# A change to a kernel

A Trainium2 kernel in raw Bass. Each change is traced through the code before it is run; then its result is given, and at the end why.

## The inputs

From the reference program:

~~~python
D_MODEL = 1024
BATCH = 1
SEQ = 512
DEPTH = 1
D_MIX = D_MODEL
HEAD_SIZE = 64
RWKV_DIM = D_MIX // 2
RWKV_HEADS = RWKV_DIM // HEAD_SIZE
POOL_DIM = D_MIX - RWKV_DIM
POOL_WINDOWS = (2, 4, 8, 16)
POOL_GROUPS = len(POOL_WINDOWS)
POOL_GROUP_DIM = POOL_DIM // POOL_GROUPS
DECAY_LORA = max(32, int(round(1.8 * D_MODEL ** 0.5 / 32)) * 32)
AAA_LORA = max(32, int(round(1.8 * D_MODEL ** 0.5 / 32)) * 32)
GATE_LORA = max(32, int(round(0.6 * D_MODEL ** 0.8 / 32)) * 32)
N_DIR = 2
RWKV_IN = 3 * RWKV_DIM + N_DIR * DECAY_LORA + N_DIR * AAA_LORA + GATE_LORA
D_IN = RWKV_IN + POOL_DIM
RWKV_SPLITS = (RWKV_DIM, 2 * RWKV_DIM, 3 * RWKV_DIM,
               3 * RWKV_DIM + N_DIR * DECAY_LORA,
               3 * RWKV_DIM + N_DIR * DECAY_LORA + N_DIR * AAA_LORA)
GN_EPS = 64e-5
RMS_EPS = 1e-5
N_KEYS = 128
N_EXPERTS = N_KEYS * N_KEYS
PEER_HEADS = 8
PEER_TOPK = 16
PEER_QDIM = 256
PEER_KHALF = PEER_QDIM // 2
PEER_BLOCK = 128
DEPTH_2 = 2
CHUNK = 64
def setup_inputs(seed=0):
    out = dict(first_inputs(seed))
    for name, value in second_inputs(seed + 1).items():
        if name != "x":
            out[name + "_2"] = value
    return out
def setup_inputs(seed=0):
    import zlib
    import numpy as np
    out = dict(_drawn_inputs(seed))
    spreads = {}
    factors = {'mem_norm_2': 8.0,
     'gla_gate_b_2': 3.506,
     'gla_out_norm_2': 13.565,
     'mem_qk_norm_2': 8.0,
     'conv_b_2': 2.848}
    for name, (base, spread) in spreads.items():
        noise = np.random.default_rng([zlib.crc32(name.encode()), seed]).standard_normal(out[name].shape)
        drawn = base * np.exp(spread * noise) if base else spread * noise
        out[name] = __import__('jax').numpy.asarray(drawn.astype(out[name].dtype))
    for name, factor in factors.items():
        out[name] = (out[name] * factor).astype(out[name].dtype)
    return out
~~~

## The kernel

This version passes the check below. Parts that the changes do not touch are left out, as marked.

~~~python
from contextlib import ExitStack
from itertools import islice
import concourse.bass as bass
from concourse import mybir
F32 = mybir.dt.float32
BF16 = mybir.dt.bfloat16
F16 = mybir.dt.float16
GATE_SCALE = 2.0 ** 15
U32 = mybir.dt.uint32
I32 = mybir.dt.int32
ALU = mybir.AluOpType
ACT = mybir.ActivationFunctionType
AX = mybir.AxisListType.X
P = 128
ALIGN = 256
S = 512
ST = S // P
D = 1024
DT = D // P
HEAD = 64
RW = 512
RT = RW // P
# ... lines 23 to 32 left out
TOPK = 16
# ... lines 34 to 125 left out
    for ins in (lambda: nc.vector.tensor_tensor(t, of, inv, ALU.mult),
                lambda: nc.vector.tensor_tensor(t, t, inv, ALU.mult),
                lambda: nc.vector.tensor_scalar(t, t, -0.5, 1.5, ALU.mult, ALU.add),
                lambda: nc.vector.tensor_tensor(inv, inv, t, ALU.mult)):
# ... lines 130 to 190 left out
    def products(self, pe, i, b, out, x_high, x_low, rows=lambda k: P, ready=None):
# ... lines 192 to 208 left out
class LateNorm:
# ... lines 210 to 241 left out
    def square(self, act, k):
# ... lines 243 to 251 left out
        before = self.total if k >= 2 else self.sq[:, 0, :]
# ... lines 253 to 306 left out
        for rows, ks, columns, source in self.sources[b][0]:
# ... lines 308 to 319 left out
def whole_piece(source, n, width):
    return [(slice(0, P), slice(0, n), slice(0, width), source)], n, width
def packed_columns(w, k0, k1, parts):
    loads, at = [], 0
    for t, first, n in parts:
        loads.append((slice(0, P), slice(0, k1 - k0), slice(at, at + n), w[t, :, k0:k1, first:first + n]))
# ... lines 326 to 328 left out
def packed_rows(w, t, part):
    loads = []
    for q, m in enumerate(((0, 1), (2,))[part]):
        here, at = slice(2 * q, 2 * q + 2), 0
        for of, first, n in packed_parts(m):
            loads.append((slice(at, at + n), here, slice(0, P), w[t, first:first + n, of:of + GH + 1:GH, :]))
            at += n
    if part:
        loads.append((slice(0, P), slice(2, 4), slice(0, P), w[t, :, 2 * GH:2 * GH + 2, :]))
# ... lines 338 to 347 left out
PLACE_OF = (0, 2, 4, 1, 3, 5)
# ... lines 349 to 355 left out
def residual_split(nc, c, name, stream, k_tiles, parts, high, low, begun=0, whole=None, rows=lambda k: P, late=None, following=None, ahead=0, store=None, shared=False):
# ... lines 357 to 360 left out
    with ExitStack() as ctx:
        stream.split_into(ctx, 4 if parts == 2 else 3)
        ps = [ctx.enter_context(nc.psum_tensor(f"{name}_ps{s}", [P, S], F32)) for s in range(banks)]
# ... lines 364 to 369 left out
        with nc.Block() as block:
# ... lines 371 to 401 left out
            if late or whole is not None:
                @block.scalar
                def _(act):
                    if whole is not None:
                        for k in range(k_tiles):
                            r = slice(0, rows(k))
                            nc.scalar.activation(high[r, k, :].bitcast(F32R), whole[r, k, :], ACT.Copy).then_inc(y_high, 1)
                    if late:
                        nc.scalar.preload_act_table_set("natural_log_exp_and_others")
                        for k in range(DT - 1):
                            act.wait_ge(added, k + 1)
                            late.square(act, k)
            @block.vector
            def _(dve):
                if late:
                    late.begin(dve)
                if whole is not None:
                    for b in range(begun):
                        stream.make_high(dve, b)
                    for k in range(k_tiles):
                        r = slice(0, rows(k))
# ... lines 423 to 429 left out
                for b, (tile, part) in enumerate(order):
# ... lines 431 to 434 left out
                    if part < parts - 1:
# ... lines 436 to 445 left out
            def _(pe):
                def passes(b, tile, k, k0):
                    r = slice(0, rows(k))
# ... lines 449 to 452 left out
                for part, (k0, k1) in enumerate(spans):
                    for k in range(k0, k1):
                        if whole is not None:
                            pe.wait_ge(y_low, k + 1)
                        for tile in range(2):
                            b = 2 * part + tile
# ... lines 459 to 463 left out
                for b, (tile, part) in enumerate(order):
                    if tile < 2:
                        continue
                    if part == 0 and tile >= banks:
                        pe.wait_ge(added, tile - banks + 1)
                    pe.wait_ge(stream.low_made, b + 1)
                    k0, k1 = spans[part]
# ... lines 471 to 477 left out
class DownPieces:
# ... lines 479 to 490 left out
    def load(self, sp, j):
        b, up = self.first + j, self.up
        tile, part = self.order[j]
        k0, k1 = self.spans[part]
# ... lines 495 to 506 left out
def feed_forward(nc, c, name, weights, down, late, conv, ff_high, ff_low, after=None, following=None, ahead=0, store=None):
# ... lines 508 to 512 left out
    with ExitStack() as ctx:
# ... lines 514 to 516 left out
        ps = [ctx.enter_context(nc.psum_tensor(f"{name}_ps{s}", [P, S], F32)) for s in range(slots)]
# ... lines 518 to 528 left out
        with nc.Block() as block:
# ... lines 530 to 547 left out
            def _(pe):
# ... lines 549 to 557 left out
                for j, (tile, part) in enumerate(down.order):
                    k0, k1 = down.spans[part]
                    if part == 0 and tile >= banks:
# ... lines 561 to 570 left out
            def _(act):
                late.square(act, DT - 1)
# ... lines 573 to 584 left out
                if after is not None:
                    nc.scalar.preload_act_table_set("natural_log_exp_and_others")
                    for k in range(DT - 1):
                        act.wait_ge(added, k + 1)
                        after.square(act, k)
            @block.vector
            def _(dve):
                def gate(pair, p):
                    dve.wait_ge(gated, pair + 1)
                    dve.wait_ge(ff_low_made, pair + 1)
                    nc.vector.tensor_tensor(ff[:, p, :], cv[:, 2 * p, :], cv[:, 2 * p + 1, :], ALU.mult).then_inc(multiplied, 1)
                    dve.wait_ge(multiplied, pair + 1 + pairs)
                    take_high(nc, tile3(ff_high, pair), ff[:, p, :]).then_inc(ff_split, 1)
# ... lines 598 to 627 left out
                for j, (tile, part) in enumerate(down.order):
                    if j + weights.SPLIT < down.total:
                        down.make_high(dve, j + weights.SPLIT)
                    if part < down.PARTS - 1:
# ... lines 632 to 641 left out
            def _(pool):
# ... lines 643 to 652 left out
                def take_ff_low(pair, p):
                    pool.wait_ge(ff_split, pair + 1)
                    pool.sem_inc(ff_met, 1)
                    take_low(nc, tile3(ff_low, pair), ff[:, p, :], tile3(ff_high, pair)).then_inc(ff_low_made, 1)
# ... lines 657 to 666 left out
def mixer_in(nc, c, x_t, w, p_t, o, room, keep, pool_w, inv_count, tanh_w, ups):
# ... lines 668 to 673 left out
    with late.room, ExitStack() as ctx:
# ... lines 675 to 680 left out
        ps = [ctx.enter_context(nc.psum_tensor(f"in_ps{s}", [P, S], F32)) for s in range(slots)]
# ... lines 682 to 698 left out
        with nc.Block() as block:
# ... lines 700 to 755 left out
            def _(act):
# ... lines 757 to 759 left out
                for k in range(DT):
# ... lines 761 to 763 left out
                    late.square(act, k)
# ... lines 765 to 849 left out
    def ends(self, instruction, name):
        assert self.names[self.next % len(self.names)] == name, (self.names[self.next % len(self.names)], name)
        self.next += 1
        return instruction.then_inc(self.sem, 1)
    def wait(self, engine, turn, name):
        engine.wait_ge(self.sem, turn * len(self.names) + self.names.index(name) + 1 + self.start)
# ... lines 856 to 858 left out
class ScanAhead:
    KINDS = ("Lt", "L", "zk", "qb", "qk")
    def __init__(self, nc, c, ctx, p_t, kk, lw, a, kd, roots):
# ... lines 862 to 869 left out
        self.q = [sb("q", [P, S])[:, :], c.y[:, 8, :]]
        self.mid = sb("mid", [P, ST])
        self.f = [sb(f"f{d}", [P, ST]) for d in range(2)]
        self.state = sb("state", [P, 2, P])
        self.roots = roots
        self.scaled = sem("key_scaled")
        self.upper, self.lower, self.unit = (sb(x, [P, HEAD]) for x in ("block_upper", "block_lower", "block_unit"))
        self.filled, self.made, self.met = sem("filled"), sem("constants_made"), sem("pool_wait_met")
        kinds = self.kinds = self.KINDS
        mats = ["Lt0", "Lt1", "L0", "L1", "zk0", "zk1", "qb0", "qb1", "qk0", "qk1"]
# ... lines 880 to 894 stand in the diff
        self.dve_s = [Steps(sem(f"vector_done{d}"), dve_names) for d in range(2)]
        self.act_s = [Steps(sem(f"scalar_done{d}"), act_names[d]) for d in range(2)]
        self.pool_s = [Steps(sem(f"pool_done{d}"), pool_names) for d in range(2)]
    def constants(self, pool):
        nc, c = self.nc, self.c
        nc.gpsimd.memset(self.restart[:, :], 1.0).then_inc(self.filled, 1)
        pool.wait_ge(self.filled, 1)
        nc.gpsimd.memset(self.restart[:, :].rearrange("p (c s) -> p c s", s=P)[:, :, 0:1], 0.0).then_inc(self.made, 1)
        nc.gpsimd.memset(self.f[1][:, :], 0.0).then_inc(self.made, 1)
        nc.gpsimd.memset(self.state[:, :, :], 0.0).then_inc(self.made, 1)
        made = 3
        for own, of_ in ((self.upper, c.upper), (self.lower, c.lower), (self.unit, c.ident)):
            for x in (slice(0, HEAD), slice(HEAD, P)):
# ... lines 908 to 913 left out
    def decay_pool(self, pool, d, m):
# ... lines 915 to 918 left out
        middle = slice(P // 2, P // 2 + 1)
        done, other = self.pool_s[d], self.before(d, m)
        self.dve_s[d].wait(pool, m, "g")
        if other[1] >= 0:
            self.pe_s[other[0]].wait(pool, other[1], "U")
# ... lines 924 to 935 left out
        here, there = (slice(0, ST - 1), slice(1, ST)) if d == 0 else (slice(1, ST), slice(0, ST - 1))
        last = slice(P - 1, P) if d == 0 else slice(0, 1)
        done.ends(nc.gpsimd.tensor_tensor(f[d][:, here], flat(chunks(gt)[:, here, last]), mid[:, there], ALU.add), "f")
        done.ends(nc.gpsimd.tensor_tensor(ez[:, :], gt, decay, ALU.subtract), "gz")
    def prepare_pool(self, pool, d, m):
        nc, q, bb, ek = self.nc, self.q[d], self.bb, self.ek
        act_s, pool_s = self.act_s[d], self.pool_s[d]
        act_s.wait(pool, m, "eq")
        pool.sem_inc(self.met, 1)
        pool_s.ends(nc.gpsimd.tensor_tensor(q, tile3(self.p_t, T_R + m), q, ALU.mult), "q")
        act_s.wait(pool, m, "ek")
# ... lines 947 to 953 left out
    def prepare_act(self, act, d, m, at):
        nc, gt, ez = self.nc, self.gt, self.ez
        act_s, pool_s = self.act_s[d], self.pool_s[d]
        if at == (2, 0):
            pool_s.wait(act, m, "gt")
            act_s.ends(nc.scalar.activation(self.q[d], gt, ACT.Exp, scale=-EXP_MINUS_HALF), "eq")
        if at == (2, 1):
            act_s.ends(nc.scalar.activation(self.ek[:, :], gt, ACT.Exp, scale=EXP_MINUS_HALF), "ek")
        if at == (3, 0):
            pool_s.wait(act, m, "gz")
            act_s.ends(nc.scalar.activation(ez[:, :], ez[:, :], ACT.Exp, scale=-EXP_MINUS_HALF), "ez")
            act_s.ends(nc.scalar.activation(self.f[d][:, :], self.f[d][:, :], ACT.Exp, scale=-EXP_MINUS_HALF), "f")
    def scale_key(self, m):
        self.nc.vector.tensor_tensor(tile3(self.kk, m), tile3(self.kk, m), self.roots[:, m, :], ALU.mult).then_inc(self.scaled, 1)
    def prepare_dve(self, dve, d, m, at):
        ez, other = self.ez, self.before(d, m)
        done = self.dve_s[d]
# ... lines 971 to 974 left out
        if at == (4, 0):
            self.act_s[d].wait(dve, m, "ez")
# ... lines 977 to 979 left out
def mixer_gates(nc, c, p_t, tanh_w, ups, kk, lw, a, kd, gate, bonus, ahead):
    with ExitStack() as ctx:
# ... lines 982 to 990 left out
        ps = ctx.enter_context(nc.psum_tensor("gates_ps", [P, 4, S], F32))
# ... lines 992 to 998 left out
        parts = (slice(0, 1), slice(1, 2), slice(2, RT))
        paired = [d * RT + m for m in range(RT) for d in range(2)]
        damped = sem("damped")
        with nc.Block() as block:
            @block.scalar
            def _(act):
                def square(m):
# ... lines 1006 to 1014 left out
                square(0)
                for at, n in enumerate(paired):
                    act.wait_ge(product, at + 1)
                    nc.scalar.activation(a[:, n, :], ps[:, at % 4, :], ACT.Sigmoid, bias=col(c, "a0", n)).then_inc(drained, 1)
                    if at + 1 < RT:
                        square(at + 1)
# ... lines 1021 to 1047 left out
            def _(pe):
# ... lines 1049 to 1051 left out
                def gate_tile(n):
                    pe.wait_ge(drained, n - 3)
                    m = n % RT
                    cols = slice(m * P, (m + 1) * P)
                    bank = ps[:, n % 4, :]
                    if n == first_gate:
                        pe.wait_ge(low_ready, 2)
                    nc.tensor.matmul(bank, gu[:, 0, cols], low[:, 0, :], start=True, stop=False)
                    nc.tensor.matmul(bank, gu[0:GATE - P, 1, cols], low[0:GATE - P, 1, :], start=False, stop=True).then_inc(product, 1)
                def pair_of_tiles(at):
# ... lines 1062 to 1064 left out
                    cols = slice(m * P, (m + 1) * P)
                    up, x = (au, p_t[:, T_AD, :]) if at < first_decay else (wu, tanh_w)
                    for d in range(2):
                        rows = slice(d * LORA, (d + 1) * LORA)
# ... lines 1069 to 1084 left out
            def _(dve):
# ... lines 1086 to 1094 left out
                def pair(m):
                    dve.wait_ge(key_made, 2 * m + 2)
                    nc.vector.tensor_tensor(ksum[:, m, :], kd[:, m, :], kd[:, RT + m, :], ALU.add).then_inc(pair_added, 1)
                    dve.wait_ge(pair_added, m + 1)
                    nc.vector.scalar_tensor_tensor(out=ksum[:, m, :], in0=ksum[:, m, :], scalar=col(c, "r_k", m), in1=p_t[:, T_R + m, :],
                                                   op0=ALU.mult, op1=ALU.mult).then_inc(pair_made, 1)
# ... lines 1101 to 1111 left out
                for m in range(RT):
                    key(RT + m)
                    key(m)
                    pair(m)
# ... lines 1116 to 1126 left out
                ahead.scale_key(0)
# ... lines 1128 to 1133 left out
def norm_and_out(nc, c, name, forward, backward, gate, bonus, y_high, y_low, w_out, late, following):
# ... lines 1135 to 1139 left out
    with ExitStack() as ctx:
# ... lines 1141 to 1150 left out
        ps = [ctx.enter_context(nc.psum_tensor(f"{name}_ps{s}", [P, S], F32)) for s in range(banks)]
# ... lines 1152 to 1157 left out
        with nc.Block() as block:
# ... lines 1159 to 1178 left out
            def _(pe):
# ... lines 1180 to 1189 left out
                def passes(b, k):
                    tile, part = order[b]
                    at = k - spans[part][0]
# ... lines 1193 to 1219 left out
                for b in range(2 * banks, pieces):
                    tile, part = order[b]
                    if part == 0:
                        pe.wait_ge(added, tile - banks + 1)
                    pe.wait_ge(stream.low_made, b + 1)
                    for k in range(*spans[part]):
# ... lines 1226 to 1228 left out
            def _(act):
                def square(m):
# ... lines 1231 to 1253 left out
                square(0)
                square(1)
# ... lines 1256 to 1258 left out
                for m in range(RT):
                    if m + 2 < RT:
                        square(m + 2)
# ... lines 1262 to 1264 left out
                for k in range(DT - 1):
                    act.wait_ge(added, k + 1)
                    late.square(act, k)
            @block.vector
            def _(dve):
# ... lines 1270 to 1317 left out
                for b in range(banks, pieces):
                    tile, part = order[b]
# ... lines 1320 to 1323 left out
                    if part == 0:
# ... lines 1325 to 1333 left out
def mixer_scan(nc, c, ahead, p_t, kk, lw, a, kd, o, back):
    pw = c.h[:, 0:2, :].rearrange("p a (c s) -> p (a c) s", s=P)
    square = c.h[:, 2:4, :].rearrange("p a (c s) -> p (a c) s", s=P)
    units = lambda x: x.rearrange("p a (c s) -> p (a c) s", s=P)
    zk_t = units(p_t[:, T_WD:T_WD + 2, :])
    with ExitStack() as ctx:
# ... lines 1340 to 1351 left out
        decayed = sb("decayed", [P, P])
        sa = sb("sa", [P, 2, 2, HEAD])
        inverse_t = sb("inverse_t", [P, 2 * ST, HEAD])
        ps = [ctx.enter_context(nc.psum_tensor(f"scan_ps{n}", [P, 4, P], F32)) for n in range(8)]
        kinds, s_met = ahead.kinds, ahead.met
        pe_s, dve_s, act_s, pool_s = ahead.pe_s, ahead.dve_s, ahead.act_s, ahead.pool_s
        pair = lambda x: x.rearrange("p c (a d) -> p c a d", a=2)
        chunk_at = lambda d, n: n if d == 0 else ST - 1 - n
        to = [{"zk": zk_t, "qb": qb_t[d], "qk": qk_t[d]} for d in range(2)]
        nothing = lambda at: None
# ... lines 1362 to 1368 stand in the diff
            return {"Lt": upper if d == 0 else lower, "L": other, "zk": first, "qb": with_self, "qk": with_self}[kind][:, :].unsqueeze(1)
        with nc.Block() as block:
            @block.gpsimd
            def _(pool):
                def front(d, m):
                    units_ = unit[:, :].unsqueeze(1).to_broadcast([P, 2 * ST, HEAD])
                    dve_s[d].wait(pool, m, "Lt1")
                    pool.sem_inc(s_met, 1)
                    pool_s[d].ends(nc.gpsimd.tensor_tensor(inverse_t[:, :, :], square[:, :, HEAD:P], units_, ALU.add), "Tt")
                    dve_s[d].wait(pool, m, "L1")
# ... lines 1379 to 1387 left out
            def _(act):
                def front(d, m, at):
                    if at == "begin":
                        pe_s[d].wait(act, m, "tr_z")
                        act_s[d].ends(nc.scalar.activation(rhs[d][:, :, 0:2, :], pair(ps[0][:, :, :]), ACT.Copy), "zn")
                        pe_s[d].wait(act, m, "tr_b")
                        act_s[d].ends(nc.scalar.activation(b_n[d][:, :, :], ps[1][:, :, :], ACT.Copy), "bn")
                    if at == 0:
                        pe_s[d].wait(act, m, "tr_k")
                        act_s[d].ends(nc.scalar.activation(k_n[d][:, :, :], ps[2][:, :, :], ACT.Copy), "kn")
                        if d == 0:
                            pe_s[d].wait(act, m, "tr_v")
                            act_s[d].ends(nc.scalar.activation(v_n[m % 2][:, :, :, :], pair(ps[3][:, :, :]), ACT.Copy), "vn")
                    if at == 2:
                        dve_s[d].wait(act, m, "L1")
                        for h in range(2):
                            act_s[d].ends(nc.scalar.activation(pw[second_half[d], ST * h:ST * h + ST, HEAD:P], ps[2 + h][second_half[d], :, HEAD:P], ACT.Copy), f"low{h}")
                    if at == "end":
                        pe_s[d].wait(act, m, "U")
                        act_s[d].ends(nc.scalar.activation(rhs[d][:, :, 2:4, :], pair(ps[2][:, :, :]), ACT.Copy), "U")
                def solve(d, m, beside):
                    for n in range(1, LEVELS):
                        for i in range(4):
                            pe_s[d].wait(act, m, f"E{n}{i}")
# ... lines 1412 to 1420 stand in the diff
                        beside(n)
                        pe_s[d].wait(act, m, f"out{n}")
                        t = chunk_at(d, n)
                        act_s[d].ends(nc.scalar.activation(tile3(back if d else o, m)[:, t * P:(t + 1) * P], ps[6 + n % 2][:, 0, :], ACT.Copy), f"out{n}")
                    beside("end")
                def turns(m, more):
                    solve(0, m, lambda at: ahead.prepare_act(act, 1, m, at))
                    steps(0, m, lambda at: front(1, m, at))
                    solve(1, m, (lambda at: ahead.prepare_act(act, 0, m + 1, at)) if more else nothing)
# ... lines 1430 to 1435 left out
            def _(dve):
                def front(d, m, at):
                    if at not in range(len(kinds)):
                        return
                    kind, done = kinds[at], dve_s[d]
                    pe_s[d].wait(dve, m, kind)
                    if kind in ("Lt", "L"):
                        block = mask_of(d, kind).to_broadcast([P, ST, HEAD])
                        for h in range(2):
                            own = square[:, ST * h:ST * h + ST, HEAD:P] if kind == "Lt" else pw[:, ST * h:ST * h + ST, 0:HEAD]
# ... lines 1446 to 1450 left out
                def solve(d, m, beside):
                    done = dve_s[d]
                    beside((0, 1))
                    for n in range(1, LEVELS):
                        for i in range(4):
                            mine = inverse_t[:, of_group(i), :]
                            pe_s[d].wait(dve, m, f"T{n}{i}")
                            done.ends(nc.vector.scalar_tensor_tensor(out=mine, in0=mine, scalar=2.0, in1=t_bank[i][:, 0:2, 0:HEAD], op0=ALU.mult, op1=ALU.add), f"T{n}{i}")
                            if i % 2:
                                beside((n, i // 2))
                    for h in range(2):
# ... lines 1462 to 1480 stand in the diff
                        else:
                            pe_s[d].wait(dve, m, f"sa_mm{n}")
                            done.ends(nc.vector.tensor_tensor(s_a, ps[4][:, 0, :].rearrange("p (a d) -> p a d", a=2), u, ALU.add), f"sa{n}")
                        beside(2 * n - 2)
                        if n == ST - 1:
                            break
                        step = f[d][:, t:t + 1]
                        now, new = state[:, n % 2, :], state[:, (n + 1) % 2, :]
                        if n == 0:
                            act_s[d].wait(dve, m, "f")
# ... lines 1491 to 1494 left out
                        pe_s[d].wait(dve, m, f"kv{n}")
                        for rows in (slice(0, HEAD), slice(HEAD, P)):
# ... lines 1497 to 1512 left out
            def _(pe):
# ... lines 1514 to 1516 left out
                def turned(d, m, n, x, source):
                    for t in range(ST):
                        ins = nc.tensor.transpose(ps[n][:, t, :], chunk(source, t), c.ident[:, :])
                    pe_s[d].ends(ins, f"tr_{x}")
                def matrices(d, m, n):
                    kind = kinds[n]
                    left, right = of[d][kind]
                    if n == 0:
                        act_s[d].wait(pe, m, "bn")
                    elif n == 1:
                        act_s[d].wait(pe, m, "vn" if d == 0 else "kn")
                    elif n == 2:
                        dve_s[d].wait(pe, m, "Lt1")
                    elif n == 3:
                        dve_s[d].wait(pe, m, "L1")
                        act_s[d].wait(pe, m, "low1")
                    else:
                        dve_s[d].wait(pe, m, "zk1")
                    for t in range(ST):
# ... lines 1536 to 1540 left out
                        if kind == "L":
                            for h in range(2):
                                ins = nc.tensor.matmul(ps[2 * n + h][second_half[d], t, HEAD:P], to_[half[h], second_half[d]], of_[half[h], first_half[d]], start=True, stop=True)
# ... lines 1544 to 1546 left out
                    pe_s[d].ends(ins, kind)
                def front(d, m, at):
                    if at == "ahead":
                        dve_s[d].wait(pe, m, "z")
# ... lines 1551 to 1559 left out
                    elif at == "end":
                        dve_s[d].wait(pe, m, "qb1")
# ... lines 1562 to 1565 left out
                        pe_s[d].ends(ins, "U")
                    else:
                        matrices(d, m, at - 1)
                def solve(d, m):
                    for n in range(1, LEVELS):
                        for i in range(4):
                            if n == 1:
                                pool_s[d].wait(pe, m, "less")
                                if i == 3:
                                    dve_s[d].wait(pe, m, "qk1")
                            else:
                                dve_s[d].wait(pe, m, f"T{n - 1}{i}")
                            for k in range(2):
                                u = 2 * i + k
                                for x in half:
                                    ins = nc.tensor.matmul(e_bank[i][x, k, 0:HEAD], inverse_t[x, u, :], pw[x, u, 0:HEAD], start=True, stop=True)
                            pe_s[d].ends(ins, f"E{n}{i}")
                        for i in range(4):
                            act_s[d].wait(pe, m, f"E{n}{i}")
                            if n == 1 and i == 0:
                                dve_s[d].wait(pe, m, "qk0")
                            if n == 1 and i == 3:
                                act_s[d].wait(pe, m, "U")
                            for k in range(2):
                                u = 2 * i + k
                                for x in half:
                                    ins = nc.tensor.matmul(t_bank[i][x, k, 0:HEAD], square[x, u, 0:HEAD], inverse_t[x, u, :], start=True, stop=True)
                            pe_s[d].ends(ins, f"T{n}{i}")
                    one, two_ = first_half[d], second_half[d]
                    for h in range(2):
                        dve_s[d].wait(pe, m, f"T{LEVELS - 1}{2 * h + 1}")
                        for t in range(ST):
# ... lines 1598 to 1615 stand in the diff
                    beside("begin")
                    for n in range(ST):
                        t = chunk_at(d, n)
                        if n:
                            dve_s[d].wait(pe, m, f"state{n - 1}")
                            pe_s[d].ends(nc.tensor.matmul(ps[4][:, 0, :], z_t[:, t, :], state[:, n % 2, :], start=True, stop=True), f"sa_mm{n}")
                            beside(2 * n - 1)
                        if n < ST - 1:
                            for h in range(2):
                                nc.tensor.matmul(ps[5][half[h], 0, half[h]], k_n[d][:, t, half[h]], v_n[m % 2][:, t, h, :], start=True, stop=False)
                            dve_s[d].wait(pe, m, f"sa{n}")
                            for h in range(2):
                                ins = nc.tensor.matmul(ps[5][half[h], 0, half[h]], b_n[d][:, t, half[h]], sa[:, n % 2, h, :], start=False, stop=True)
                            pe_s[d].ends(ins, f"kv{n}")
                        bank = ps[6 + n % 2]
                        if n >= 2:
                            act_s[d].wait(pe, m, f"out{n - 2}")
                        for h in range(2):
                            nc.tensor.matmul(bank[half[h], 0, :], v_n[m % 2][:, t, h, :], qk_t[d][:, ST * h + t, :], start=True, stop=False)
                        if n:
                            for h in range(2):
                                nc.tensor.matmul(bank[half[h], 0, :], state[:, n % 2, half[h]], chunk(q[d], t), start=False, stop=False)
                        if n == ST - 1:
                            dve_s[d].wait(pe, m, f"sa{n}")
                        for h in range(2):
                            ins = nc.tensor.matmul(bank[half[h], 0, :], sa[:, n % 2, h, :], qb_t[d][:, ST * h + t, :], start=False, stop=True)
                        pe_s[d].ends(ins, f"out{n}")
# ... lines 1643 to 1645 left out
                def turns(m, more):
                    solve(0, m)
                    steps(0, m, lambda at: front(1, m, at))
                    act_s[0].wait(pe, m, f"out{ST - 1}")
                    solve(1, m)
                    steps(1, m, (lambda at: front(0, m + 1, at)) if more else nothing)
                    act_s[1].wait(pe, m, f"out{ST - 1}")
# ... lines 1653 to 1657 left out
def peer_scores(nc, c, weights, late, keys_t, scores, topk, ahead):
# ... lines 1659 to 1661 left out
    with ExitStack() as ctx:
        keys = ctx.enter_context(nc.sbuf_tensor("wq_keys", [P, slots, KEYS], F32))
        q = ctx.enter_context(nc.sbuf_tensor("wq_q", [P, slots, S], F32))
        ps = [ctx.enter_context(nc.psum_tensor(f"wq_ps{s}", [P, S], F32)) for s in range(slots)]
# ... lines 1666 to 1674 left out
        with nc.Block() as block:
# ... lines 1676 to 1741 left out
            def _(act):
                nc.scalar.preload_act_table_set("natural_log_exp_and_others")
                late.square(act, DT - 1)
# ... lines 1745 to 1754 left out
class TopK:
    def __init__(self, nc, c, ctx, scores, idx, gate):
        half = 2 * HEADS
# ... lines 1758 to 1769 left out
        self.part = sb("part", [P, 2, HEADS, TOPK], U32)
# ... lines 1771 to 1793 left out
        rows = found.shape[1]
# ... lines 1795 to 1838 left out
    def numbers(self, dve, t, pause=lambda: None):
        nc, best, where, cand, pos, part, top = self.nc, self.best, self.where, self.cand, self.pos, self.part, self.top
        done = lambda ins: self.done(dve, ins)
# ... lines 1842 to 1845 left out
        both = best[:, :, :].rearrange("p (h a) k -> p h a k", a=2)
        nc.vector.tensor_copy(self.where_f[:, :, :], where[:, :, :])
        shape = [P, HEADS, TOPK, TOPK]
        square = lambda x: x[:, :, :].rearrange("p h (a b) -> p h a b", a=TOPK)
        done(nc.vector.tensor_tensor(square(cand), both[:, :, 0, :].unsqueeze(3).to_broadcast(shape),
# ... lines 1851 to 1853 left out
        nc.vector.tensor_scalar(part[:, 0, :, :], pos[:, :, :], 4, None, ALU.logical_shift_right)
        nc.vector.tensor_scalar(part[:, 1, :, :], pos[:, :, :], 15, None, ALU.bitwise_and)
# ... lines 1856 to 1859 left out
        done(nc.vector.tensor_copy(self.part_f[:, :, :, :], part[:, :, :, :]))
        keys_of = self.where_f[:, :, :].rearrange("p (h a) k -> p h a k", a=2)
        for a in range(2):
            done(nc.vector.tensor_tensor(square(cand), self.part_f[:, a, :, :].unsqueeze(3).to_broadcast(shape),
                                         self.ranks[:, :].unsqueeze(1).unsqueeze(1).to_broadcast(shape), ALU.is_equal))
            pause()
            done(nc.vector.tensor_tensor(square(cand), square(cand), keys_of[:, :, a, :].unsqueeze(2).to_broadcast(shape), ALU.mult))
            pause()
            done(nc.vector.tensor_reduce(self.number[:, a, :, :], square(cand), AX, ALU.add))
# ... lines 1869 to 1918 left out
            sem(f"key_{x}") for x in ("done", "copied", "rooted", "squared", "summed", "logged", "raised", "normed", "kept"))
# ... lines 1920 to 2068 left out
class FirstTable:
    HEAD = SLOTS - 1
# ... lines 2071 to 2132 left out
def experts_first(nc, c, u, table, act_d, g_d, topk, h_n, dots, second):
# ... lines 2134 to 2137 left out
    ahead = SLOTS - 1
    assert rest + BODY == KEYS and groups * group == P and U_TILES == topk.PAUSES
    with ExitStack() as ctx:
# ... lines 2141 to 2148 left out
        rows = [topk.scores[:, 0, n * 8:(n + 1) * 8, :].rearrange("p a k -> p (a k)") for n in range(2)]
# ... lines 2150 to 2157 left out
        part = [sb(f"part{n}", [P, P, 2], F16) for n in range(2)]
# ... lines 2159 to 2163 left out
        ps = [ctx.enter_context(nc.psum_tensor(f"eu_ps{n}", [P, 512], F32)) for n in range(2)]
# ... lines 2165 to 2190 left out
        with nc.Block() as block:
# ... lines 2192 to 2238 left out
            def _(dve):
# ... lines 2240 to 2256 left out
                def split_gates(q):
# ... lines 2258 to 2263 left out
                    nc.vector.tensor_copy(part[0][:, :, :], twice(left[:, :])).then_inc(split, 1)
                    dve.wait_ge(split, q * 4 + 2)
                    nc.vector.tensor_tensor(left[:, :], left[:, :], part[0][:, :, 0], ALU.subtract).then_inc(split, 1)
                    dve.wait_ge(split, q * 4 + 3)
                    nc.vector.tensor_copy(part[1][:, :, :], twice(left[:, :])).then_inc(split, 1)
# ... lines 2269 to 2428 left out
    ahead = SLOTS - 1
# ... lines 2430 to 2439 left out
        rows = sb("rows", [P, 4, D])
# ... lines 2441 to 2609 left out
def diff_attention(nc, c, qk, v, strips, lam, mem_k, mem_v, projection):
# ... lines 2611 to 2614 left out
    with ExitStack() as ctx:
# ... lines 2616 to 2630 left out
        ps = [[ctx.enter_context(nc.psum_tensor(f"da_ps{a}{b}", [P, S], F32)) for b in range(2)] for a in range(2)]
# ... lines 2632 to 2651 left out
        with nc.Block() as block:
# ... lines 2653 to 2665 left out
            def _(pe):
# ... lines 2667 to 2685 left out
                def add_values(i):
# ... lines 2687 to 2692 left out
                    mine = blocks(i)
# ... lines 2694 to 2711 left out
            def _(dve):
# ... lines 2713 to 2724 left out
                def second(i):
# ... lines 2726 to 2728 left out
                    mine = logits[:, i % logs, 1, 0:width(i)]
                    nc.vector.tensor_scalar(mine, mine, per[:, i % 2, 1:2], lam[:, 0:1], ALU.mult, ALU.mult).then_inc(second_made, 1)
# ... lines 2731 to 2766 left out
            def _(act):
                def raise_(i, j):
                    mine = logits[:, i % logs, j, 0:width(i)]
                    act.wait_ge(biased, 2 * i + j + 1)
                    nc.scalar.activation(mine, mine, ACT.Exp, scale=-1.0, bias=least[:, i % 2, j:j + 1], accum_out=sums[:, i % 2, j:j + 1]).then_inc(raised, 1)
# ... lines 2772 to 2777 left out
                def square(h):
# ... lines 2779 to 2801 left out
def memory_and_out(nc, c, name, q, k, v, r, stream, late, following, gain, kept_banks):
# ... lines 2803 to 2805 left out
    half = DT // 2
# ... lines 2807 to 2811 left out
    with ExitStack() as ctx:
# ... lines 2813 to 2824 left out
        ps = [ctx.enter_context(nc.psum_tensor(f"{name}_scores{h}", [P, S], F32)) for h in range(2)]
# ... lines 2826 to 2834 left out
        with nc.Block() as block:
# ... lines 2836 to 2905 left out
            def _(dve):
# ... lines 2907 to 2919 left out
                def weigh(j):
# ... lines 2921 to 2923 left out
                    mine = w[:, j % 2, :, :]
                    nc.vector.tensor_tensor(mine, mine, sums[:, j % 2, :].unsqueeze(2).to_broadcast([P, 2, MEM]), ALU.mult).then_inc(weighed, 1)
# ... lines 2926 to 2966 left out
            def _(pe):
# ... lines 2968 to 2995 left out
                def passes(tile, at):
                    part, kk = at // half, at % half
# ... lines 2998 to 3029 left out
                for tile in range(banks, DT):
                    pe.wait_ge(added, tile - banks + 1)
                    for part in range(2):
                        pe.wait_ge(stream.low_made, at_piece[tile, part] + 1)
# ... lines 3034 to 3044 left out
def project_diff(nc, c, a, stream, begun, qk, v, strips, lam):
# ... lines 3046 to 3048 left out
    half = DT // 2
    with ExitStack() as ctx:
# ... lines 3051 to 3063 left out
        gain, head_gain, pair = small[:, 0:DT], small[:, 8:11], small[:, 11:13]
# ... lines 3065 to 3069 left out
        ps = [ctx.enter_context(nc.psum_tensor(f"qkv_ps{n}", [P, S], F32)) for n in range(ring)]
# ... lines 3071 to 3083 left out
        with nc.Block() as block:
# ... lines 3085 to 3109 left out
            def _(act):
# ... lines 3111 to 3142 left out
                nc.scalar.activation(pair, other[:, 0:2], ACT.Exp).then_inc(lam_raised, 1)
# ... lines 3144 to 3156 left out
            def _(dve):
# ... lines 3158 to 3189 left out
                for n in range(2):
                    nc.vector.tensor_tensor(pair[:, n:n + 1], col(c, "lambda", 2 * n), col(c, "lambda", 2 * n + 1), ALU.mult).then_inc(multiplied, 1)
# ... lines 3192 to 3235 left out
            def _(pe):
# ... lines 3237 to 3279 left out
                nc.tensor.matmul(other[:, 0:2], c.ones[:, :], pair, start=True, stop=True).then_inc(lam_summed, 1)
# ... lines 3281 to 3313 left out
class GlaEnd:
# ... lines 3315 to 3318 left out
    def square(self, act, h, a):
        _, rows, _ = out_place(h, a)
# ... lines 3321 to 3331 left out
        tile, rows, _ = out_place(h, a)
# ... lines 3333 to 3335 left out
def gla_attention(nc, c, columns, qk, v, r, log_a, output_gates, late, projection, gain, kept_banks):
    chunks = S // GC
    steps = chunks - 1
    half = DT // 2
    with ExitStack() as ctx:
# ... lines 3341 to 3374 left out
        def kv_at(n):
            bank, half = kv_place[n]
# ... lines 3377 to 3387 left out
        with nc.Block() as block:
# ... lines 3389 to 3419 left out
            def _(dve):
# ... lines 3421 to 3449 left out
                def keep_scores(h):
                    mine = scores[:, h % 2, :, :]
# ... lines 3452 to 3456 left out
                    nc.vector.copy_predicated(mine, spread(mask_past), ps_past[:, :, :]).then_inc(past_kept, 1)
# ... lines 3458 to 3460 left out
                    nc.vector.copy_predicated(mine, spread(mask_future), ps_future[:, :, :]).then_inc(future_kept, 1)
# ... lines 3462 to 3519 left out
            def _(act):
# ... lines 3521 to 3553 left out
                for s in range(GH + 1):
# ... lines 3555 to 3559 left out
                    if s == GH - 1:
                        nc.scalar.preload_act_table(ACT.Silu)
                        for first, last in ((0, PACKED - 1), (PACKED - 1, PACKED)):
                            act.wait_ge(gates_kept, last)
                            for n in range(first, last):
                                mine = r[PLACE_OF[n]]
                                nc.scalar.activation(mine, mine, ACT.Silu).then_inc(swished, 1)
# ... lines 3567 to 3570 left out
            def _(pe):
# ... lines 3572 to 3603 left out
                def output(h, a):
# ... lines 3605 to 3607 left out
                    bank = out_bank(h, a)
# ... lines 3609 to 3663 left out
def build(nc, a, out):
    with ExitStack() as ctx:
# ... lines 3666 to 3687 left out
        for layer in range(2):
            with ExitStack() as weights_room:
# ... lines 3690 to 3695 left out
                else:
                    sum_room = weights_room.enter_context(ExitStack())
                    with nc.sbuf_tensor("at1_mem_q", [P, 2, S], F32) as mem_q, nc.sbuf_tensor("at1_r", [P, GH, S], F32) as r, \
                            nc.sbuf_tensor("gla_gain", [P, 4, 2], F32) as gain, ExitStack() as tail_room:
# ... lines 3700 to 3719 left out
def mixed_onto_residual(nc, c, name, stream, k_tiles, rows=lambda k: P, late=None, following=None, shared=False):
# ... lines 3721 to 3725 left out
def mixer(nc, c, a):
    with ExitStack() as ctx:
# ... lines 3728 to 3737 left out
        with ExitStack() as inner:
            kk, lw, decay_a, kd = (inner.enter_context(nc.sbuf_tensor(f"mix_{n}", [P, t, S], F32))
# ... lines 3740 to 3776 left out
        half = DT // 2
# ... lines 3778 to 3790 left out
        half = DT // 2
# ... lines 3792 to 3802 left out
def project_gla(nc, c, a, stream, begun, late, output_gates, qk, v, spare, mem_q, log_a):
    lag, ring = 4, 5
    half = DT // 2
# ... lines 3806 to 3814 left out
    with ExitStack() as ctx:
# ... lines 3816 to 3826 left out
        ps = [ctx.enter_context(nc.psum_tensor(f"glav_ps{n}", [P, S], F32)) for n in range(ring)]
# ... lines 3828 to 3836 left out
        with nc.Block() as block:
# ... lines 3838 to 3890 left out
            def _(dve):
                def keep(u):
                    kind, n = kinds[u]
                    dve.wait_ge(stream.used, pieces_of[u][-1] + 1)
                    bank, inv = ps[u % ring], late.inv
                    if kind == "gl":
                        nc.vector.tensor_tensor(low_rank[:, :], bank[0:16, :], inv[0:16, :], ALU.mult).then_inc(kept, 1)
                    elif kind == "mq":
                        nc.vector.tensor_tensor(mem_q[:, n, :], bank[:, :], inv[:, :], ALU.mult).then_inc(kept, 1)
# ... lines 3900 to 4099 left out
    half = BUCKETS // 2
# ... lines 4101 to 4118 left out
~~~

## The check

Each version is built for the chip and then run in the instruction-level simulator with its race detector on. The run must end, and the outputs must be finite and agree with the reference within bounds. A version can fail by a data race, a semaphore race, a deadlock, NaN or inf, wrong values, a read of memory that it has not written, or a refusal by the build. The simulator fills memory that was never written with NaN and refuses most reads of bytes that still belong to an earlier tile.

## Change 1, to the kernel above

~~~diff
--- before.py
+++ after.py
@@ -880,15 +880,15 @@
         levels = []
         for n in range(1, LEVELS):
             levels += [f"{x}{n}{i}" for x in "ET" for i in range(4)]
-        solved = ["C0", "Y0", "C1", "Y1", "X0", "X1"]
+        solved = ["C0", "Y0", "C1", "Y1a", "Y1b", "X0", "X1a", "X1b"]
         tail = list(kinds) + ["U"] + levels + solved + ["z_t"]
         for n in range(ST):
             tail += (["sa_mm%d" % n] if n else []) + (["kv%d" % n] if n < ST - 1 else []) + ["out%d" % n]
         pe_names = [["tr_z", "tr_b", "tr_k"] + (["tr_v"] if d == 0 else []) + tail for d in range(2)]
-        dve_names = ["g", "z"] + mats + [x for x in levels if x[0] == "T"] + ["C0", "C1", "X0", "X1"]
+        dve_names = ["g", "z"] + mats + [x for x in levels if x[0] == "T"] + ["C0", "C1", "Y1b", "X1b"]
         for n in range(ST):
             dve_names += [f"sa{n}"] + ([] if n else ["z_t"]) + ([f"decayed{n}", f"state{n}"] if n < ST - 1 else [])
-        tail = ["low0", "low1", "U"] + [x for x in levels if x[0] == "E"] + ["Y0", "Y1"] + ["out%d" % n for n in range(ST)]
+        tail = ["low0", "low1", "U"] + [x for x in levels if x[0] == "E"] + ["Y0", "Y1a", "X0", "X1a"] + ["out%d" % n for n in range(ST)]
         act_names = [["eq", "ek", "ez", "f", "zn", "bn", "kn"] + (["vn"] if d == 0 else []) + tail for d in range(2)]
         pool_names = ["e", "gt", "middle", "f", "gz", "q", "ka", "kb", "bb", "Tt", "less"]
         self.pe_s = [Steps(sem(f"products_done{d}"), pe_names[d]) for d in range(2)]
@@ -1362,7 +1362,7 @@
         half = [slice(0, HEAD), slice(HEAD, P)]
         first_half, second_half = (half[0], half[1]), (half[1], half[0])
         e_bank, t_bank = (ps[3], ps[4], ps[5], ps[1]), (ps[0], ps[6], ps[7], ps[2])
-        c_bank, y_bank = (ps[3], ps[1]), (ps[0], ps[2])
+        c_bank, y_bank = (ps[3], ps[1]), (ps[0], ps[2], ps[7])
         of_group = lambda i: slice(2 * i, 2 * i + 2)
         def mask_of(d, kind):
             first, other, with_self = (c.upper, lower, c.upper_eq) if d == 0 else (c.lower, upper, c.lower_eq)
@@ -1412,9 +1412,10 @@
                             act_s[d].ends(nc.scalar.activation(square[:, of_group(i), 0:HEAD], e_bank[i][:, 0:2, 0:HEAD], ACT.Copy), f"E{n}{i}")
                             if i % 2:
                                 beside((n - 1, i // 2))
-                    for h in range(2):
-                        pe_s[d].wait(act, m, f"Y{h}")
-                        act_s[d].ends(nc.scalar.activation(rhs[d][:, :, h:4:2, :], pair(y_bank[h][:, :, :]), ACT.Copy), f"Y{h}")
+                    for name, rows in (("Y", first_half[d]), ("X", second_half[d])):
+                        for h, ts, part in ((0, slice(0, ST), "0"), (1, slice(0, 2), "1a")):
+                            pe_s[d].wait(act, m, name + part)
+                            act_s[d].ends(nc.scalar.activation(rhs[d][rows, ts, h:4:2, :], pair(y_bank[h][rows, ts, :]), ACT.Copy), name + part)
                 def steps(d, m, beside):
                     beside("begin")
                     for n in range(ST):
@@ -1462,19 +1463,19 @@
                         mine = first_half[d]
                         pe_s[d].wait(dve, m, f"C{h}")
                         done.ends(nc.vector.tensor_copy(square[mine, ST * h:ST * h + ST, HEAD:P], c_bank[h][mine, :, 0:HEAD]), f"C{h}")
-                    if d == 0 and m + 1 < RT:
-                        ahead.scale_key(m + 1)
-                    for h in range(2):
-                        mine = rhs[d][second_half[d], :, h:4:2, :]
-                        pe_s[d].wait(dve, m, f"X{h}")
-                        done.ends(nc.vector.tensor_tensor(mine, pair(c_bank[h][second_half[d], :, :]), mine, ALU.add), f"X{h}")
+                    for name, rows in (("Y1b", first_half[d]), ("X1b", second_half[d])):
+                        pe_s[d].wait(dve, m, name)
+                        done.ends(nc.vector.tensor_copy(rhs[d][rows, 2:ST, 1:4:2, :], pair(y_bank[2][rows, 2:ST, :])), name)
+                        if name == "Y1b" and d == 0 and m + 1 < RT:
+                            ahead.scale_key(m + 1)
                 def steps(d, m, beside):
                     done = dve_s[d]
                     for n in range(ST):
                         t = chunk_at(d, n)
                         s_a, u = sa[:, n % 2, :, :], rhs[d][:, t, 2:4, :]
                         if n == 0:
-                            done.wait(dve, m, "X1")
+                            done.wait(dve, m, "X1b")
+                            act_s[d].wait(dve, m, "X1a")
                             done.ends(nc.vector.tensor_copy(s_a, u), "sa0")
                             pe_s[d].wait(dve, m, "z_t")
                             done.ends(nc.vector.tensor_copy(z_t[:, :, :], ps[4][:, :, :]), "z_t")
@@ -1598,18 +1599,27 @@
                             ins = nc.tensor.matmul(c_bank[h][one, t, 0:HEAD], pw[two_, ST * h + t, HEAD:P], inverse_t[two_, ST * h + t, :], start=True, stop=True)
                         pe_s[d].ends(ins, f"C{h}")
                         for t in range(ST):
-                            for x in range(2):
-                                ins = nc.tensor.matmul(y_bank[h][half[x], t, :], inverse_t[half[x], ST * h + t, :], rhs[d][half[x], t, h:4:2, :], start=True, stop=True)
-                        pe_s[d].ends(ins, f"Y{h}")
-                    for h in range(2):
-                        dve_s[d].wait(pe, m, f"C{h}")
-                        act_s[d].wait(pe, m, f"Y{h}")
-                        for t in range(ST):
-                            ins = nc.tensor.matmul(c_bank[h][two_, t, :], square[one, ST * h + t, HEAD:P], rhs[d][one, t, h:4:2, :], start=True, stop=True)
-                        pe_s[d].ends(ins, f"X{h}")
+                            bank, opens = y_bank[2 if h and t >= 2 else h], t == 0 or (h == 1 and t == 2)
+                            for x in (one, two_):
+                                ins = nc.tensor.matmul(bank[x, t, :], inverse_t[x, ST * h + t, :], rhs[d][x, t, h:4:2, :], start=(x == one or opens), stop=(x == one))
+                            if h and t == 1:
+                                pe_s[d].ends(ins, "Y1a")
+                        pe_s[d].ends(ins, "Y1b" if h else "Y0")
+                    for h, ts, part in ((0, (0, 1, 2, 3), "0"), (1, (0, 1), "1a"), (1, (2, 3), "1b")):
+                        if part != "1b":
+                            dve_s[d].wait(pe, m, f"C{h}")
+                            act_s[d].wait(pe, m, "Y" + part)
+                        else:
+                            dve_s[d].wait(pe, m, "Y1b")
+                        for t in ts:
+                            ins = nc.tensor.matmul(y_bank[2 if part == "1b" else h][two_, t, :], square[one, ST * h + t, HEAD:P], rhs[d][one, t, h:4:2, :],
+                                                   start=False, stop=(t == ts[-1]))
+                        pe_s[d].ends(ins, "X" + part)
                 def steps(d, m, beside):
+                    act_s[d].wait(pe, m, "X0")
                     beside("ahead")
-                    dve_s[d].wait(pe, m, "X1")
+                    act_s[d].wait(pe, m, "X1a")
+                    dve_s[d].wait(pe, m, "X1b")
                     for t in range(ST):
                         ins = nc.tensor.transpose(ps[4][:, t, :], rhs[d][:, t, 0:2, :].rearrange("p a d -> p (a d)"), c.ident[:, :])
                     pe_s[d].ends(ins, "z_t")
~~~

### Trace

1. The diff, hunk by hunk.
 - Name lists: PE `solved` becomes `C0 Y0 C1 Y1a Y1b X0 X1a X1b`. The DVE tail becomes `C0 C1 Y1b X1b`. The ACT list gains `Y0 Y1a X0 X1a` after the E names.
 - `y_bank` gains `ps[7]` as a third bank.
 - ACT `solve`: four copies into `rhs[d]`, from `ps[0]` and `ps[2]`, by half of the rows.
 - DVE `solve`: the X adds go. Two copies from `ps[7]` come in, and `scale_key` moves between them.
 - DVE `steps`: the wait `X1` becomes `X1b` plus an ACT wait `X1a`.
 - PE `solve`: Y leaves the second half open, and X accumulates onto it in the Y banks instead of `c_bank`.
 - PE `steps`: a wait `X0` before `beside("ahead")`, and waits `X1a` and `X1b` after it.

2. Name order. `ends` asserts that calls follow the list. PE: h=0 gives `C0`, then four t, then `Y0`. h=1 gives `C1`, `Y1a` inside the loop at t=1, and `Y1b` after t=3. The tuple loop then gives `X0`, `X1a`, `X1b`. This equals the list. ACT: the outer loop over `Y`, `X` with parts `0`, `1a` gives Y0, Y1a, X0, X1a. DVE: C0, C1, Y1b, X1b. All match, and `wait` takes its length and index from the same lists. A hidden line that still named `Y1` or `X1` would raise an error, but no printed line does.

3. Does accumulation start properly? Take d=0: `one` is partitions 0-63 and `two_` is 64-127. h=0, bank `ps[0]`: at t=0 both halves have start=True. At t=1, `one` has start=True and `two_` has start=False. The Trainium skill's PSUM page says a first matmul clears bits over the whole bank, but only on the 32-partition quadrants it writes. So `one`'s repeated starts clear quadrants 0-1 and leave quadrants 2-3 alone. In quadrants 2-3, t=0 clears all columns and sets 0-127. Columns 128-511 are clear, so t=1..3 with start=False overwrite and set their bits. X then adds at t=0..3.

4. The same for h=1. t=0 opens `ps[2]`, t=1 overwrites columns 128-255. t=2 picks `ps[7]` and opens it, since `h == 1 and t == 2`, and t=3 overwrites columns 384-511. X1a covers t=0,1 in `ps[2]`, X1b covers t=2,3 in `ps[7]`: the same columns as Y. For d=1 the halves swap and the quadrants stay disjoint. No stale value from the T level or from an earlier output is added, because each bank has its opening matmul in `two_`.

5. Is the value the same? Before, X was `c_bank[two_] + rhs[two_]`, with `rhs[two_]` holding the copied Y. Now Y in `two_` stays in PSUM and `square[one] x rhs[one]` adds onto it. The operands are unchanged: `square[one, ..., HEAD:P]` as lhsT, `rhs[one, t, h:4:2, :]` as rhs. The sums agree up to rounding.

6. When is `ps[7]` free? It is `t_bank[2]`. Its last T reader is DVE `T{LEVELS-1}2`. Before h=1, PE waits for `T{LEVELS-1}3`, which DVE counts later. As an output bank it is used by n=1 and n=3, and `act_s[...].wait(pe, m, f"out{ST - 1}")` stands before the next solve. Within the same direction, out1 writes `ps[7]` after PE has passed the `X1b` wait, so DVE has finished reading. The first Y into `ps[0]` follows `T..1`, so T0's read is done. `ps[2]`, which is `t_bank[3]`, is covered by T3.

7. Bank collisions. ACT Y0 reads `ps[0][one]` while PE goes on to C1 in `ps[1]` and Y in `ps[2]` and `ps[7]`. PE X0 writes `ps[0][two_]` only after ACT `Y0`. ACT Y1a reads `ps[2][one]` while PE writes `ps[7]` or `ps[0]`; X1a waits for ACT `Y1a`. DVE Y1b reads `ps[7][one]`; X1b waits for DVE `Y1b`. ACT X0 and X1a and DVE X1b each wait for their PE name, and PE next writes elsewhere. Row tiles: Y in `two_` uses row group `two_` and X uses row group `one` into the same quadrants, but the ACT or DVE wait implies that Y completed.

8. `rhs` hazards. Y0's copy overwrites `rhs[one, :, 0::2]` after PE `Y0`, which was its reader. Y1a overwrites t=0,1 of the odd entries after PE `Y1a`; Y of t=2,3 reads other bytes, which DVE overwrites after `Y1b`. X0 reads what ACT Y0 wrote, X1a what ACT Y1a wrote, X1b what DVE Y1b wrote, each behind its own wait. The `two_` rows are overwritten after X; the last PE reader of them was Y. ACT X0 and DVE X1b touch interleaved but different entries.

9. Readers after solve. DVE `sa0` reads `rhs[:, t, 2:4, :]`, with t=0 or 3. It waits for own `X1b` and ACT `X1a`, and the latter counts Y0, Y1a and X0 too. Later `u` reads follow on the same engine. PE `z_t` transposes wait for `X1a` and `X1b`. Everything written is covered.

10. What does `beside("ahead")` overwrite before `X1a` is waited for? Its body is left out. Before the change it ran with `X1` unread in `ps[1]` (`c_bank[1]`), so a passing version could not have put `tr_b` there. ACT reads `tr_z` from `ps[0]`, `tr_b` from `ps[1]`, `tr_k` from `ps[2]`, and the PE list has them in that order. So only `tr_z` into `ps[0]` fits, and the new wait on ACT `X0` covers exactly that bank. Were `tr_k` in it, `ps[2]` would be exposed, but the enforced order puts `tr_b` first.

11. `front` inside `steps` writes banks 0-3 after `X1a`, so `ps[2]` is drained. `c_bank` now carries only C: `ps[3]` and `ps[1]` are read by DVE before X, so PE is past that by the `C{h}` waits.

12. Cycles. PE X0 needs DVE C0 and ACT Y0; both need only earlier PE names. X1a needs C1 and Y1a. X1b needs DVE Y1b, which follows C1. ACT X0 and X1a need PE X0 and X1a, with no need of steps. DVE X1b follows `scale_key`, which has no wait printed. No loop forms.

13. `scale_key(m + 1)` still runs once for d=0, on DVE, later by one copy; its semaphore count is unchanged. Its consumers are not between.

14. Legality. `pair` on `[64, 2, 128]` gives `[64, 2, 2, 64]`; `rhs[rows, 2:ST, 1:4:2, :]` has the same shape. ACT and DVE may read PSUM, and each has one PSUM input. Matmul outputs are 128 fp32 columns in one bank. Slice comparison `x == one` works, since `one` and `two_` differ.

15. Weighing. The riskiest access is the early transpose into `ps[0]` while ACT may still be reading X0; `act_s[d].wait(pe, m, "X0")` closes it. The next is the open accumulation across halves, closed by `opens` per bank and by disjoint quadrants. What remains is hidden text, in the "ahead" body and in any use of old names. The forecast is that the version passes.

Verdict before the run: it passes the check (chance of passing: 87 in 100).

### Result

The version passed the check. It also gave the right result on a Trainium2 chip.

## Why change 1 passed

A near version failed with a data race:

~~~text
PsumBankConflict: PSUM bank conflict (core 0): Activation READ(scan_ps2) and the earlier PE WRITE(scan_ps2) both use PSUM bank 2, partitions 0-31, and nothing orders them: the earlier instruction is PE instruction #840 and engine Activation is only synchronized with PE instructions through #837.
Prior Instruction I-3347 :  PE Matmult out=[dt.float32@scan_ps2_set+384:[[512, 64], [1, 128]]] in=[dt.float32@scan_rhs0_set+832:[[1024, 64], [128, 2], [1, 64]], dt.float32@scan_inverse_t_set+448:[[512, 64], [1, 64]]] start_tensor_calc=True stop_tensor_calc=True tile_size=(64, 64) tile_position=(0, 0) 
[cut]
~~~

From that version to this one:

~~~diff
--- before.py
+++ after.py
@@ -1363,5 +1363,5 @@
         first_half, second_half = (half[0], half[1]), (half[1], half[0])
         e_bank, t_bank = (ps[3], ps[4], ps[5], ps[1]), (ps[0], ps[6], ps[7], ps[2])
-        c_bank, y_bank = (ps[3], ps[1]), (ps[0], ps[2])
+        c_bank, y_bank = (ps[3], ps[1]), (ps[0], ps[2], ps[7])
         of_group = lambda i: slice(2 * i, 2 * i + 2)
         def mask_of(d, kind):
@@ -1466,5 +1466,5 @@
                     for name, rows in (("Y1b", first_half[d]), ("X1b", second_half[d])):
                         pe_s[d].wait(dve, m, name)
-                        done.ends(nc.vector.tensor_copy(rhs[d][rows, 2:ST, 1:4:2, :], pair(y_bank[1][rows, 2:ST, :])), name)
+                        done.ends(nc.vector.tensor_copy(rhs[d][rows, 2:ST, 1:4:2, :], pair(y_bank[2][rows, 2:ST, :])), name)
                         if name == "Y1b" and d == 0 and m + 1 < RT:
                             ahead.scale_key(m + 1)
@@ -1600,6 +1600,7 @@
                         pe_s[d].ends(ins, f"C{h}")
                         for t in range(ST):
+                            bank, opens = y_bank[2 if h and t >= 2 else h], t == 0 or (h == 1 and t == 2)
                             for x in (one, two_):
-                                ins = nc.tensor.matmul(y_bank[h][x, t, :], inverse_t[x, ST * h + t, :], rhs[d][x, t, h:4:2, :], start=(x == one or t == 0), stop=(x == one))
+                                ins = nc.tensor.matmul(bank[x, t, :], inverse_t[x, ST * h + t, :], rhs[d][x, t, h:4:2, :], start=(x == one or opens), stop=(x == one))
                             if h and t == 1:
                                 pe_s[d].ends(ins, "Y1a")
@@ -1612,5 +1613,6 @@
                             dve_s[d].wait(pe, m, "Y1b")
                         for t in ts:
-                            ins = nc.tensor.matmul(y_bank[h][two_, t, :], square[one, ST * h + t, HEAD:P], rhs[d][one, t, h:4:2, :], start=False, stop=(t == ST - 1))
+                            ins = nc.tensor.matmul(y_bank[2 if part == "1b" else h][two_, t, :], square[one, ST * h + t, HEAD:P], rhs[d][one, t, h:4:2, :],
+                                                   start=False, stop=(t == ts[-1]))
                         pe_s[d].ends(ins, "X" + part)
                 def steps(d, m, beside):
~~~

The easiest place to break is the split of h=1. ACT drains t=0,1 after `Y1a` while PE goes on with t=2,3. That is safe only because `bank, opens = y_bank[2 if h and t >= 2 else h], ...` sends t=2,3 to `ps[7]`. ACT's read of `ps[2]` then meets no later PE write there until `X1a`, which PE issues after `act_s[d].wait(pe, m, "Y" + part)`.

The near version kept t=2,3 in `y_bank[h]`, that is `ps[2]`. Its message shows this: PE writes `scan_ps2_set+384`, the columns of t=3, from `scan_inverse_t_set+448` (unit 7, h=1, t=3), while an Activation read of `scan_ps2` is synchronized only through PE #837 and the write is #840. Counting back from #840 (t=3 in `one`), #837 is the t=1 matmul in `two_`, which ends `Y1a`, so the reader is the `Y1a` copy. The columns differ, but bank 2 and partitions 0-31 are shared. The rule is on the skill's PSUM page, and the message enforces it: two engines must be ordered per bank and quadrant, not per address.

The new bank also needs its own opening matmul in `two_`; `opens` is true at `h == 1 and t == 2`, so t=3 finds its bits clear and overwrites, and the `X1b` matmuls add to fresh sums.

The trace in hindsight. The forecast was right. Step 7 decided it: ACT reads `ps[2]` while PE writes `ps[7]`; steps 3 and 4 closed the accumulation. Step 8 holds: `h:4:2` with h=1 picks entries 1 and 3, ACT X0 writes entries 0 and 2 of every t, and DVE X1b writes entries 1 and 3 at t=2,3 only. Against ACT X1a, which step 8 does not compare with X1b, the difference is in t, not in interleaving. Step 10 says that the "ahead" body is left out, but its first line, the wait for `z`, is printed; from the rest it inferred that only `tr_z` runs there. The pass shows that what runs there meets no conflict in the simulator, and the chip run gave the right result; neither shows which transposes it holds.

To carry over. When a drain of a PSUM tile is split so that it starts before the matmuls end, check that the remaining matmuls write another bank or quadrant than the one being read or are ordered after that read, and that any new bank gets its own opening matmul in every quadrant that later accumulates.
